# A change to a kernel

A Trainium2 kernel in Tile for eight cores. Each change is traced through the code before it is run; then its result is given, and at the end why.

## The inputs

From the reference program:

~~~python
D_MODEL = 1024
BATCH = 1
SEQ = 256
DEPTH = 1
N_MEM = 256
EPS = 1e-6
NEG = -1e30
ROPE_THETA = 10000.0
MOBA_HEADS = 8
MOBA_HD = 64
MOBA_WIDTH = MOBA_HEADS * MOBA_HD
MOBA_BLOCK = 256
MOBA_TOPK = 3
Q_CHUNK = 128
GMLP_GROUPS = 8
GMLP_GD = 64
GMLP_WIDTH = GMLP_GROUPS * GMLP_GD
GMLP_CHUNK = 128
N_BRANCH = 2
IN_COLS = 3 * MOBA_WIDTH + 2 * GMLP_WIDTH + N_BRANCH * D_MODEL
XA_HEADS = 4
XA_HD = 128
XA_WIDTH = XA_HEADS * XA_HD
PEER_HEADS = 8
PEER_NKEYS = 128
PEER_N = PEER_NKEYS * PEER_NKEYS
PEER_DQ = 256
PEER_TOPK = 16
PEER_TOK_CHUNK = 128
kernel_name = "moba_gmlp_gated_peer_hybrid"
_drawn_inputs = setup_float32
def setup_float32(seed: int = 0) -> dict:
    key = jax.random.key(0)
    ks = jax.random.split(key, 24)
    def nrm(k, shape, scale):
        return jax.random.normal(k, shape, jnp.float32) * scale
    def gain(k, shape):
        return 1.0 + 0.01 * jax.random.normal(k, shape, jnp.float32)
    return {
        "x": nrm(ks[0], (BATCH, SEQ, D_MODEL), 1.0),
        "mem": nrm(ks[1], (BATCH, N_MEM, D_MODEL), 1.0),
        "norm_mix_g": gain(ks[2], (DEPTH, D_MODEL)),
        "w_in": nrm(ks[3], (DEPTH, D_MODEL, IN_COLS), D_MODEL ** -0.5),
        "moba_w_proj": nrm(ks[4], (DEPTH, MOBA_WIDTH, D_MODEL), MOBA_WIDTH ** -0.5),
        "gmlp_norm_g": gain(ks[5], (DEPTH, GMLP_WIDTH)),
        "gmlp_w_s": nrm(ks[6], (DEPTH, GMLP_GROUPS, GMLP_CHUNK, GMLP_CHUNK), GMLP_CHUNK ** -0.5),
        "gmlp_b_s": 1.0 + 0.1 * jax.random.normal(ks[7], (DEPTH, GMLP_GROUPS, GMLP_CHUNK), jnp.float32),
        "gmlp_w_proj": nrm(ks[8], (DEPTH, GMLP_WIDTH, D_MODEL), GMLP_WIDTH ** -0.5),
        "w_out": nrm(ks[9], (DEPTH, D_MODEL, D_MODEL), D_MODEL ** -0.5),
        "norm_xa_g": gain(ks[10], (DEPTH, D_MODEL)),
        "norm_mem_g": gain(ks[11], (DEPTH, D_MODEL)),
        "xa_w_q": nrm(ks[12], (DEPTH, D_MODEL, XA_WIDTH), D_MODEL ** -0.5),
        "xa_w_kv": nrm(ks[13], (DEPTH, D_MODEL, 2 * XA_WIDTH), D_MODEL ** -0.5),
        "xa_w_o": nrm(ks[14], (DEPTH, XA_WIDTH, D_MODEL), XA_WIDTH ** -0.5),
        "norm_ffn_g": gain(ks[15], (DEPTH, D_MODEL)),
        "peer_w_q": nrm(ks[16], (DEPTH, D_MODEL, PEER_HEADS * PEER_DQ), D_MODEL ** -0.5),
        "peer_subkeys": nrm(ks[17], (DEPTH, PEER_HEADS, 2, PEER_NKEYS, PEER_DQ // 2), (PEER_DQ // 2) ** -0.5),
        "peer_w_down": nrm(ks[18], (DEPTH, PEER_N, D_MODEL), D_MODEL ** -0.5),
        "peer_w_up": nrm(ks[19], (DEPTH, PEER_N, D_MODEL), 0.3),
        "final_g": gain(ks[20], (D_MODEL,)),
    }
def setup_float32(seed=0):
    import zlib
    import numpy as np
    out = dict(_drawn_inputs(seed))
    spreads = {}
    factors = {'norm_mix_g': 4.807,
     'gmlp_norm_g': 7.836,
     'norm_xa_g': 8.0,
     'norm_mem_g': 8.0,
     'norm_ffn_g': 32.4,
     'final_g': 34.772}
    for name, (base, spread) in spreads.items():
        noise = np.random.default_rng([zlib.crc32(name.encode()), seed]).standard_normal(out[name].shape)
        drawn = base * np.exp(spread * noise) if base else spread * noise
        out[name] = __import__('jax').numpy.asarray(drawn.astype(out[name].dtype))
    for name, factor in factors.items():
        out[name] = (out[name] * factor).astype(out[name].dtype)
    return out
def setup_inputs():
    return {k: jnp.asarray(v).astype(jnp.bfloat16) for k, v in setup_float32(0).items()}
~~~

## The kernel

This version passes the check below. Parts that the changes do not touch are left out, as marked.

~~~python
import numpy as np
import concourse.bass as bass
from concourse import mybir
BF = mybir.dt.bfloat16
F16 = mybir.dt.float16
F32 = mybir.dt.float32
I32 = mybir.dt.int32
ALU = mybir.AluOpType
ACT = mybir.ActivationFunctionType
AX = mybir.AxisListType
C8 = ("core_a", "core_b", "hbm")
GROUPS = [list(range(8))]
EPS = 1e-6
DEBUG = False
WDB = 4
def input_shard_spec():
    return {
        "gmlp_norm_g": (None, C8),
        "gmlp_w_s": (None, C8, None, None),
        "gmlp_b_s": (None, C8, None),
        "xa_w_kv": (None, None, C8),
        "peer_w_q": (None, None, C8),
        "peer_subkeys": (None, C8, None, None, None),
        "peer_w_down": (None, C8, None),
        "peer_w_up": (None, C8, None),
    }
def kernel(tc, ins, outs):
    nc = tc.nc
    V, S, G, T, Y = nc.vector, nc.scalar, nc.gpsimd, nc.tensor, nc.sync
# ... lines 30 to 38 left out
    def sb(shape, dt, name, tag=None):
        p = late[0] or early
        return p.tile(shape, dt, name=name, tag=tag or name)
    def keep(shape, dt, name):
        return pool.tile(shape, dt, name=name, tag=name)
    def ps(shape, dt, name):
        return psp.tile(shape, dt, name=name, tag="b")
    def after(load, gate):
        tc.add_manual_dep(load.ins, gate.ins.name, mybir.DependencyInfo(
            mybir.DependencyClass.Sync, mybir.DependencyReason.DATA), reason="load order")
    def dump(name, ap, dt):
        if not DEBUG:
            return
        d = nc.dram_tensor("dbg_" + name, list(ap.shape), dt)
        Y.dma_start(out=d[tuple(slice(None) for _ in ap.shape)], in_=ap)
    pid_y = Y.partition_id()
    def const(arr, name):
        return nc.inline_tensor(np.ascontiguousarray(arr), name=name)
# ... lines 57 to 72 left out
    code = np.concatenate([(np.arange(8)[:, None] * 16 + np.arange(8)[None, :]).ravel(),
                           np.arange(8, 16), np.arange(8, 16) * 16])
# ... lines 75 to 87 left out
    queue = []
    def ld(out, in_, depth=3, gate=None):
        i = Y.dma_start(out=out, in_=in_)
        if len(queue) >= depth:
            after(i, queue[-depth])
        if gate is not None:
            after(i, gate)
        queue.append(i)
        return i
# ... lines 97 to 101 left out
    S.dma_start(out=eyeb[:], in_=c_eye[:, :])
    graw0 = sb([8, 128], BF, "graw0")
    S.dma_start(out=graw0[:], in_=ins["norm_mix_g"][0].rearrange("(k p) -> k p", p=128))
    graw = sb([32, 128], BF, "graw")
    wA = sb([128, 8, 320], BF, "wA")
    mem_sb = sb([128, 2, 1024], BF, "mem_sb", tag="x_sb")
    def load_wA(g):
        Y.dma_start(
            out=wA[:, :, 64 * g:64 * g + 64],
            in_=ins["w_in"][0][:, bass.ds(pid_y * 64 + 512 * g, 64)].rearrange("(k p) c -> p k c", p=128),
        )
# ... lines 113 to 116 left out
    for b in range(2):
        ld(wg[:, :, 128 * b:128 * b + 128],
           ins["w_in"][0][:, bass.ds(pid_y * 128 + 2560 + 1024 * b, 128)].rearrange("(k p) c -> p k c", p=128))
    for i, n in enumerate(("norm_xa_g", "norm_mem_g", "norm_ffn_g")):
        Y.dma_start(out=graw[8 * i:8 * i + 8, :], in_=ins[n][0].rearrange("(k p) -> k p", p=128))
    Y.dma_start(out=graw[24:25, :], in_=ins["gmlp_b_s"][0])
    Y.dma_start(out=mem_sb[:], in_=ins["mem"][0].rearrange("(j p) d -> p j d", p=128))
    Y.dma_start(out=cb[:], in_=c_b[:, :])
    ws = sb([128, 128], BF, "ws")
# ... lines 126 to 128 left out
    kvw = sb([128, 8, 128], BF, "kvw")
    ld(kvw[:], ins["xa_w_kv"][0].rearrange("(k p) c -> p k c", p=128))
    xo = sb([32, 1024], BF, "xo")
    wp = sb([128, 8, 1024], BF, "wp")
# ... lines 133 to 138 left out
    for i in range(2):
        for b in range(2):
            for r in range(2):
                o_ = (slice(4 * r, 4 * r + 4), slice(512 * i, 512 * i + 512))
                ld(wp[(slice(64 * b, 64 * b + 64),) + o_], wpv[b][(slice(None),) + o_])
    ld(xo[:], ins["x"][0][bass.ds(pid_y * 32, 32), :])
    wov = ins["w_out"][0].rearrange("(k p) n -> p k n", p=128)
    for i in range(8):
        ld(wo[:, i], wov[:, i])
    xaqv = ins["xa_w_q"][0].rearrange("(k p) n -> p k n", p=128)
    for i in range(4):
        ld(xaq[:, 2 * i:2 * i + 2], xaqv[:, 2 * i:2 * i + 2])
    xaov = ins["xa_w_o"][0].rearrange("(k p) n -> p k n", p=128)
    for i in range(4):
        ld(xao[:, i], xaov[:, i])
    wdT = keep([128, 16, 8, 128], BF, "wdT")
    wup = [keep([128, 8, 1024], BF, "wup0")]
    wuv = ins["peer_w_up"][0].rearrange("(j p) d -> p j d", p=128)
    wd_t = []
    def load_wd(j, **kw):
        t = wdp.tile([128, 1024], BF, name=f"wd{j}", tag="wd")
        ld(t[:], ins["peer_w_down"][0][128 * j:128 * j + 128, :], **kw)
        wd_t.append(t)
    for j in range(WDB):
        load_wd(j)
    ld(sk[:], ins["peer_subkeys"][0, 0].rearrange("a n d -> n a d"))
    ld(pq[:], ins["peer_w_q"][0].rearrange("(k p) n -> p k n", p=128))
    cu = keep([128, 336], I32, "cu")
    ld(cu[:], c_u[:, :])
    for i in range(4):
        ld(wup[0][:, i], wuv[:, i])
    wd_done = [0]
    tps = []
    def fold_T(n):
        for _ in range(n):
            j = wd_done[0]
            if j == 16:
                return
            wd_done[0] = j + 1
            tp = ps([128, 8, 128], BF, f"wdtp{j}")
            for k in range(8):
                T.transpose(tp[:, k, :], wd_t[j][:, 128 * k:128 * k + 128], eyeb[:])
            tps.append((j, tp))
            if j + WDB < 16:
                load_wd(j + WDB)
            if j == 3:
                for i in range(4, 8):
                    ld(wup[0][:, i], wuv[:, i])
    def fold_C(n, copy):
        for _ in range(n):
            if tps:
                j, tp = tps.pop(0)
                copy(wdT[:, j], tp[:])
    V.memset(onesf[:], 1.0)
    V.memset(mhalf[:], -0.5)
    epsc = keep([128, 1], F32, "epsc")
# ... lines 195 to 199 left out
    def warm(n):
        p = ps([128, 512], F32, "warm")
        for _ in range(n):
            T.matmul(p[:], dmy[:, 0:128], dmy[:], start=True, stop=True)
    ms_cm = tc.manual_schedule(engines={mybir.EngineType.PE, mybir.EngineType.Activation, mybir.EngineType.DVE})
    ms_cm.__enter__()
# ... lines 206 to 208 left out
    def gain_cols(raw, n, dst, name):
        p = ps([128, 32], BF, name)
        T.transpose(p[:, 0:n], raw[0:n, :], eyeb[0:n, 0:n])
        V.tensor_copy(dst[:, 0:n], p[:, 0:n])
    gain_cols(graw0, 8, gT0, "gp0")
    def rsqrt_small(ss, n, dim, name, parts=128):
        v = sb([parts, n], F32, name + "_v")
        V.tensor_scalar(v[:], ss, 1.0 / dim, EPS, ALU.mult, ALU.add)
        r = sb([parts, n], F32, name + "_r")
        G.tensor_tensor(r[:], v[:], mhalf[0:parts, 0:n], ALU.pow)
        return r
    def square_rows(src, j, ss, name):
        junk = sb([128, 1024], BF, name + "_junk", tag="junk")
        S.activation(junk[:], src[:, j, :], ACT.Square, accum_out=ss[:, j:j + 1])
    def gained(src, p2, hl, g_of, name):
        pt = ps([128, 2, 256], BF, f"{name}_pt{p2}")
        for i in range(2):
            for j in range(2):
                k = 2 * p2 + i
                T.transpose(pt[:, i, 128 * j:128 * j + 128], src[:, j, 128 * k:128 * k + 128], eyeb[:])
        for i in range(2):
            k = 2 * p2 + i
            S.activation(hl[0][:, k, :], pt[:, i, :], ACT.Copy, scale=g_of(k))
        for i in range(2):
            k = 2 * p2 + i
            V.scalar_tensor_tensor(hl[1][:, k, :], pt[:, i, :], g_of(k), hl[0][:, k, :], ALU.mult, ALU.subtract)
    def bcast_rows(r, name):
        p = ps([128, 256], F32, name + "_p")
        for j in range(2):
            dg = sb([128, 128], F32, f"{name}_d{j}", tag=f"dg{j}")
            V.tensor_scalar(dg[:], eyef[:], r[:, j:j + 1], None, ALU.mult)
            T.matmul(p[:, 128 * j:128 * j + 128], onesf[:], dg[:], start=True, stop=True)
        o = sb([128, 256], F32, name, tag="rows")
        V.tensor_copy(o[:], p[:])
        return o
    xg = [sb([128, 8, 256], BF, "x_h"), sb([128, 8, 256], BF, "x_l")]
    ssx = sb([128, 2], F32, "ssx")
    square_rows(x_sb, 0, ssx, "x")
    for p2 in range(4):
        gained(x_sb, p2, xg, lambda k: gT0[:, k:k + 1], "x")
        if p2 == 1:
            square_rows(x_sb, 1, ssx, "x")
            rx = rsqrt_small(ssx[:], 2, 1024, "x")
    V.tensor_copy(eyeh[:], eyeb[:])
    pg = [ps([128, 128], F32, f"pg{j}") for j in range(2)]
# ... lines 254 to 260 left out
    for j in range(2):
        t = sb([128, 128], F32, f"gug{j}")
        S.activation(t[:], pg[j][:], ACT.Gelu_apprx_tanh, scale=rx[:, j:j + 1])
        gug.append(t)
        jk = sb([128, 64], F32, f"ggj{j}")
        S.activation(jk[:], t[:, 64:128], ACT.Square, accum_out=ssg[:, j:j + 1])
    ssr = sb([128, 8, 2], F32, "ssr")
    with tc.collective(replica_groups=GROUPS, shared_outs=[ssr[:]], sems=1) as cc:
        inc = cc.remote_dma_broadcast_einops(ssr[:], ssg[:], remote_sem=cc.sems[0], repeat="R p f -> S p R f")
        cc.wait_inc(cc.sems[0], inc, acquire=[ssr[:]])
    S.activation(tdm[:], onesf[:, 0:1], ACT.Exp)
    csr = []
    for j in range(2):
        c = sb([128, 2, 32], F32, f"csr{j}")
        V.tensor_scalar(c[:], cst[:, j], rx[:, j:j + 1], None, ALU.mult)
        csr.append(c)
    pa = []
    for j in range(2):
        p = ps([128, 192], F32, f"pa{j}")
        n = 0
        for k in range(8):
            for hl in range(2):
                T.matmul(p[:], xg[hl][:, k, 128 * j:128 * j + 128], wA[:, k, 0:192], start=n == 0, stop=n == 15)
                n += 1
        pa.append(p)
        if j == 0:
            Rx = bcast_rows(rx, "Rx")
    qT = sb([128, 256], BF, "qT")
    kTh = sb([128, 256], BF, "kTh")
    kTl = sb([128, 256], BF, "kTl")
    vh, vl = [], []
    pks = []
    qks = []
    def rope1(j):
        q4 = pa[j][:, 0:128].rearrange("p (q c) -> p q c", c=32)
        ta = sb([128, 4, 32], F32, f"ropa{j}")
        tb = sb([128, 4, 32], F32, f"ropb{j}")
        V.tensor_tensor(ta[:], q4, csr[j][:, 0:1, :].to_broadcast([128, 4, 32]), ALU.mult)
        V.tensor_tensor(tb[:], q4, csr[j][:, 1:2, :].to_broadcast([128, 4, 32]), ALU.mult)
        qk = sb([128, 2, 2, 32], F32, f"qk{j}")
        ta4 = ta[:].rearrange("p (q h) c -> p q h c", h=2)
        tb4 = tb[:].rearrange("p (q h) c -> p q h c", h=2)
        V.tensor_tensor(qk[:, :, 0, :], ta4[:, :, 0, :], tb4[:, :, 1, :], ALU.subtract)
        V.tensor_tensor(qk[:, :, 1, :], ta4[:, :, 1, :], tb4[:, :, 0, :], ALU.add)
        qkf = qk[:].rearrange("p q h c -> p q (h c)")
        pk = sb([128, 3, 2, 64], BF, f"pk{j}")
        kb = qkf[:, 1:2, :].to_broadcast([128, 2, 64])
        S.copy(pk[:, 0, 0, :], qkf[:, 0, :])
        S.copy(pk[:, 1, :, :], kb)
        qks.append((qkf, kb, pk))
        h = sb([128, 64], BF, f"vh{j}")
        S.activation(h[:], pa[j][:, 128:192], ACT.Copy, scale=rx[:, j:j + 1])
        vh.append(h)
        pks.append(pk)
    def rope2(j):
        qkf, kb, pk = qks[j]
        V.tensor_tensor(pk[:, 0, 1, :], qkf[:, 0, :], pk[:, 0, 0, :], ALU.subtract)
        V.tensor_tensor(pk[:, 2, :, :], kb, pk[:, 1, :, :], ALU.subtract)
    def rope3(j):
        l = sb([128, 64], BF, f"vl{j}")
        V.scalar_tensor_tensor(l[:], pa[j][:, 128:192], rx[:, j:j + 1], vh[j][:], ALU.mult, ALU.subtract)
        vl.append(l)
    def flip(j):
        tp = ps([128, 3, 128], BF, f"qktp{j}")
        for i in range(3):
            T.transpose(tp[:, i, :], pks[j][:, i].rearrange("p a c -> p (a c)"), eyeb[:])
        for i, d in enumerate((qT, kTh, kTl)):
            V.tensor_copy(d[:, 128 * j:128 * j + 128], tp[:, i, :])
    def scores(j):
        n = 128 * (j + 1)
        sc = ps([128, 256], F32, f"sc{j}")
        T.matmul(sc[:, :n], eyeb[:], mask[:, j, :n], start=True, stop=False)
        T.matmul(sc[:, :n], qT[:, 128 * j:128 * j + 128], kTh[:, :n], start=False, stop=False)
        T.matmul(sc[:, :n], qT[:, 128 * j:128 * j + 128], kTl[:, :n], start=False, stop=True)
        nm = sb([128, 1], F32, f"nm{j}")
        V.tensor_reduce(nm[:], sc[:, :n], AX.X, ALU.max, negate=True)
        nms = sb([128, 1], F32, f"nms{j}")
        V.tensor_scalar(nms[:], nm[:], 0.125, None, ALU.mult)
        p16 = sb([128, 256], F16, f"p16{j}")
        sm = sb([128, 1], F32, f"sm{j}")
        S.activation(p16[:, :n], sc[:, :n], ACT.Exp, bias=nms[:], scale=0.125, accum_out=sm[:])
        return p16, sm
    ozp = [sb([128, 2, 128], BF, f"ozp{j}") for j in range(2)]
    oz = sb([128, 8, 2, 32], BF, "oz")
    pTs, ops_ = [], []
    def attend_t(j, p16):
        ptp = ps([128, 2, 128], F16, f"ptp{j}")
        for i in range(j + 1):
            T.transpose(ptp[:, i, :], p16[:, 128 * i:128 * i + 128], eyeh[:])
        pT = sb([128, 2, 128], F16, f"pT{j}")
        V.tensor_copy(pT[:, :j + 1], ptp[:, :j + 1])
        pTs.append(pT)
    def attend_a(j):
        pT = pTs[j]
        op = ps([128, 64], F32, f"op{j}")
        for i in range(j + 1):
            T.matmul(op[:], pT[:, i, :], vh[i][:], start=i == 0, stop=False)
            T.matmul(op[:], pT[:, i, :], vl[i][:], start=False, stop=i == j)
        ops_.append(op)
    def ship(j):
        tp = ps([128, 2, 128], BF, f"oztp{j}")
        for h in range(2):
            T.transpose(tp[:, h, :], ozp[j][:, h, :], eyeb[:])
        o_, i_ = oz[:, 4 * j:4 * j + 4].rearrange("p s h t -> p h s t"), tp[:].rearrange("p h (s t) -> p h s t", t=32)
        if j == 0:
            S.copy(o_, i_)
        else:
            V.tensor_copy(o_, i_)
    gp2 = {}
    def gates(b, ks):
        if b not in gp2:
            gp2[b] = ps([128, 256], F32, f"gate{b}")
        for k in ks:
            for hl in range(2):
                T.matmul(gp2[b][:], wg[:, k, 128 * b:128 * b + 128], xg[hl][:, k, :],
                         start=k == 0 and hl == 0, stop=k == 7 and hl == 1)
    mg = [sb([128, 8, 256], BF, "m_h"), sb([128, 8, 256], BF, "m_l")]
    ssm = sb([128, 2], F32, "ssm")
    def mem_pair(p2):
        gained(mem_sb, p2, mg, lambda k: gT[:, 8 + k:9 + k], "m")
    rope1(0)
    rope2(0)
    rope1(1)
    gates(0, range(4))
    flip(0)
    rope2(1)
    gates(0, range(4, 6))
    flip(1)
    gain_cols(graw, 25, gT, "gp")
    for j in range(2):
        square_rows(mem_sb, j, ssm, "m")
    ssum = sb([128, 2], F32, "ssum")
    V.tensor_reduce(ssum[:], ssr[:].rearrange("p r j -> p j r"), AX.X, ALU.add)
    rv = rsqrt_small(ssum[:], 2, 512, "rv")
    s0 = scores(0)
    s1 = scores(1)
    rope3(0)
    rope3(1)
    wtp = ps([128, 128], BF, "wtp")
    T.transpose(wtp[:], ws[:], eyeb[:])
# ... lines 401 to 404 left out
    vns = []
    vnh = [sb([128, 64], BF, f"vnh{j}") for j in range(2)]
    vnl = [sb([128, 64], BF, f"vnl{j}") for j in range(2)]
    for j in range(2):
        vn = sb([128, 64], F32, f"vn{j}")
        V.scalar_tensor_tensor(vn[:], gug[j][:, 64:128], rv[:, j:j + 1], gnb[:], ALU.mult, ALU.mult)
        S.copy(vnh[j][:], vn[:])
        vns.append(vn)
    attend_t(1, s1[0])
    for j in range(2):
        V.tensor_tensor(vnl[j][:], vns[j][:], vnh[j][:], ALU.subtract)
    attend_a(0)
    zps = []
    for j in range(2):
        zp = ps([128, 64], F32, f"zp{j}")
        T.matmul(zp[:], wmT[:], vnh[j][:], start=True, stop=False)
        T.matmul(zp[:], wmT[:], vnl[j][:], start=False, stop=True)
        zps.append(zp)
        if j == 0:
# ... lines 424 to 426 left out
    for j in range(2):
        zu = sb([128, 64], F32, f"zu{j}")
        V.scalar_tensor_tensor(zu[:], zps[j][:], gT[:, 24:25], gug[j][:, 0:64], ALU.add, ALU.mult)
        S.copy(ozp[j][:, 0, 64:128], zu[:])
        zus.append(zu)
    rss = []
# ... lines 433 to 437 left out
    for j in range(2):
        V.tensor_tensor(ozp[j][:, 1, 64:128], zus[j][:], ozp[j][:, 0, 64:128], ALU.subtract)
        V.scalar_tensor_tensor(ozp[j][:, 1, 0:64], ops_[j][:], rss[j][:], ozp[j][:, 0, 0:64], ALU.mult, ALU.subtract)
    for j in range(2):
        ship(j)
    rm = rsqrt_small(ssm[:], 2, 1024, "m")
    ozr = sb([128, 8, 64], BF, "ozr")
    with tc.collective(replica_groups=GROUPS, shared_outs=[ozr[:]], sems=1) as cc:
        inc = cc.remote_dma_broadcast_einops(
            ozr[:], oz[:].rearrange("p s h t -> p s (h t)"), remote_sem=cc.sems[0], rearrange="R p S f -> S p R f")
        cc.wait_inc(cc.sems[0], inc, acquire=[ozr[:]])
    sg = sb([128, 8, 2, 32], F32, "sg")
    def gate_out(b):
        gt = sb([128, 256], F32, f"gt{b}")
        V.tensor_tensor(gt[:], gp2[b][:], Rx[:], ALU.mult)
        S.activation(gt[:], gt[:], ACT.Tanh, scale=0.5)
        G.tensor_scalar(sg[:, :, b, :], gt[:].rearrange("p (s t) -> p s t", t=32), 0.5, 0.5, ALU.mult, ALU.add)
# ... lines 455 to 461 left out
    sgr = sb([128, 8, 64], F32, "sgr")
    with tc.collective(replica_groups=GROUPS, shared_outs=[sgr[:]], sems=1) as cc:
        inc = cc.remote_dma_broadcast_einops(
            sgr[:], sg[:].rearrange("p s b t -> p s (b t)"), remote_sem=cc.sems[0], rearrange="R p S f -> S p R f")
        cc.wait_inc(cc.sems[0], inc, acquire=[sgr[:]])
    kvp = ps([128, 256], F32, "kvp")
    def kv_part(ks):
        for k in ks:
            for hl in range(2):
                T.matmul(kvp[:], kvw[:, k, :], mg[hl][:, k, :], start=k == 0 and hl == 0, stop=k == 7 and hl == 1)
    xop = ps([128, 8, 32], BF, "xop")
    for k in range(8):
# ... lines 474 to 478 left out
    ys2 = []
    for hf in range(2):
        y = [ps([128, 4, 64], F32, f"y{b}{hf}") for b in range(2)]
        for c in range(4 * hf, 4 * hf + 4):
            for r in range(8):
                for b in range(2):
                    lo = 64 * b
                    T.matmul(y[b][:, c - 4 * hf, :], wp[lo:lo + 64, r, 128 * c:128 * c + 128],
                             ozr[lo:lo + 64, r, :], start=r == 0, stop=r == 7)
        ys2.append(y)
    kv_part(range(8))
    Rm = bcast_rows(rm, "Rm")
    kvf = sb([128, 256], F32, "kvf")
    V.tensor_tensor(kvf[:], kvp[:], Rm[:], ALU.mult)
    kvs = sb([128, 2, 256], BF, "kvs")
    S.copy(kvs[:, 0, :], kvf[:])
    V.tensor_tensor(kvs[:, 1, :], kvf[:], kvs[:, 0, :], ALU.subtract)
    kvr = sb([128, 8, 512], BF, "kvr")
    with tc.collective(replica_groups=GROUPS, shared_outs=[kvr[:]], sems=1) as cc:
        inc = cc.remote_dma_broadcast_einops(
            kvr[:], kvs[:].rearrange("p h m -> p (h m)"), remote_sem=cc.sems[0], repeat="R p f -> S p R f")
        cc.wait_inc(cc.sems[0], inc, acquire=[kvr[:]])
    kv4 = kvr[:].rearrange("p r (h m) -> p r h m", h=2)
    x1p = [ps([128, 8, 32], F32, f"x1p{hf}") for hf in range(2)]
    x1t = sb([128, 8, 32], F32, "x1t")
    for hf in range(2):
        mt_ = []
        cs_ = slice(4 * hf, 4 * hf + 4)
        for b in range(2):
            t = sb([128, 4, 2, 32], F32, f"mt{b}{hf}", tag=f"mt{b}")
            V.tensor_tensor(t[:], ys2[hf][b][:].rearrange("p c (h t) -> p c h t", h=2),
                            sg4[:, cs_, b:b + 1, :].to_broadcast([128, 4, 2, 32]), ALU.mult)
            mt_.append(t)
        V.tensor_tensor(mt_[0][:], mt_[0][:], mt_[1][:], ALU.add)
        mf = sb([128, 4, 32], F32, f"mf{hf}", tag="mf")
        V.tensor_tensor(mf[:], mt_[0][:, :, 0, :], mt_[0][:, :, 1, :], ALU.add)
        S.copy(mhl[:, cs_, 0, :], mf[:])
        V.tensor_tensor(mhl[:, cs_, 1, :], mf[:], mhl[:, cs_, 0, :], ALU.subtract)
        for nb in range(8):
            for c in range(4 * hf, 4 * hf + 4):
                for hl in range(2):
                    T.matmul(x1p[hf][:, nb], wo[:, c, 128 * nb:128 * nb + 128], mhl[:, c, hl, :],
                             start=c == 4 * hf and hl == 0, stop=c == 4 * hf + 3 and hl == 1)
    V.tensor_tensor(x1t[:], x1p[0][:], xoT[:], ALU.add)
    v16 = sb([128, 4, 256], F16, "v16")
    vtp = ps([128, 2, 4, 128], F16, "vtp")
    vm = sb([128, 2, 4, 128], F16, "vm")
    V.tensor_tensor(v16[:], kv4[:, 4:8, 0, :], kv4[:, 4:8, 1, :], ALU.add)
    for h in range(4):
        for mt in range(2):
            T.transpose(vtp[:, mt, h, :], v16[:, h, 128 * mt:128 * mt + 128], eyeh[:])
    fold_T(1)
    x1T = keep([128, 8, 32], F32, "x1T")
    xg2 = sb([128, 8, 32], F32, "xg2")
    h2 = sb([128, 8, 2, 32], BF, "h2")
    sq2 = sb([128, 8, 32], F32, "sq2")
    for hf in range(2):
        s_ = slice(4 * hf, 4 * hf + 4)
        V.tensor_tensor(x1T[:, s_], x1p[1][:, s_], x1t[:, s_], ALU.add)
        V.tensor_tensor(xg2[:, s_], x1T[:, s_],
                        gT[:, 4 * hf:4 + 4 * hf].unsqueeze(2).to_broadcast([128, 4, 32]), ALU.mult)
        S.copy(h2[:, s_, 0, :], xg2[:, s_])
        S.activation(sq2[:, s_], x1T[:, s_], ACT.Square)
    for hf in range(2):
        s_ = slice(4 * hf, 4 * hf + 4)
        V.tensor_tensor(h2[:, s_, 1, :], xg2[:, s_], h2[:, s_, 0, :], ALU.subtract)
    S.copy(vm[:], vtp[:])
    fold_C(1, S.copy)
    def rms_cols(sq, name):
        p = ps([32, 1], F32, name + "_p")
        for k in range(8):
            T.matmul(p[:], sq[:, k, :], onesf[:, 0:1], start=k == 0, stop=k == 7)
        return p
    def rsqrt_cols(p, name):
        r = rsqrt_small(p[:], 1, 1024, name, parts=32)
        dg = sb([32, 32], F32, name + "_dg")
        V.tensor_scalar(dg[:], eyef[0:32, 0:32], r[:], None, ALU.mult)
        o = ps([128, 32], F32, name + "_o")
        T.matmul(o[:], onesf[0:32, :], dg[:], start=True, stop=True)
        return o
    st2 = rms_cols(sq2, "st2")
# ... lines 560 to 571 left out
    q2 = sb([128, 2, 4, 32], BF, "q2")
    S.copy(q2[:, 0], q2t[:])
    V.tensor_tensor(q2[:, 1], q2t[:], q2[:, 0], ALU.subtract)
    fold_T(1)
    sc2 = ps([128, 256], F32, "sc2")
    for i, (l, m) in enumerate(((0, 0), (0, 1), (1, 0))):
        for h in range(4):
            T.matmul(sc2[32 * h:32 * h + 32, :], q2[:, l, h, :], kv4[:, h, m, :],
                     start=i == 0, stop=i == 2, tile_position=(0, 32 * h))
    fold_T(2)
    nm2 = sb([128, 1], F32, "nm2")
    V.tensor_reduce(nm2[:], sc2[:], AX.X, ALU.max, negate=True)
    SC2 = 128.0 ** -0.5
    nms2 = sb([128, 1], F32, "nms2")
    V.tensor_scalar(nms2[:], nm2[:], SC2, None, ALU.mult)
    e2 = sb([128, 256], F32, "e2")
    sm2 = sb([128, 1], F32, "sm2")
    S.activation(e2[:], sc2[:], ACT.Exp, bias=nms2[:], scale=SC2, accum_out=sm2[:])
    fold_C(3, S.copy)
    rs2 = sb([128, 1], F32, "rs2")
    V.reciprocal(rs2[:], sm2[:])
    p2 = sb([128, 256], F16, "p2")
    V.tensor_scalar(p2[:], e2[:], rs2[:], None, ALU.mult)
    p2p = ps([128, 2, 128], F16, "p2p")
    for mt in range(2):
        T.transpose(p2p[:, mt, :], p2[:, 128 * mt:128 * mt + 128], eyeh[:])
    fold_T(1)
    p2T = sb([128, 2, 128], F16, "p2T")
    V.tensor_copy(p2T[:], p2p[:])
# ... lines 601 to 605 left out
    V.tensor_copy(o2T[:], o2p[:])
    fold_C(1, S.copy)
    x2T = keep([128, 8, 32], F32, "x2T")
    xg3 = sb([128, 8, 32], F32, "xg3", tag="xg2")
    sq3 = sb([128, 8, 32], F32, "sq3", tag="sq2")
    for hf in range(2):
        s_ = slice(4 * hf, 4 * hf + 4)
        x2p = ps([128, 4, 32], F32, f"x2p{hf}")
        for nb in range(4 * hf, 4 * hf + 4):
            for h in range(4):
                T.matmul(x2p[:, nb - 4 * hf], xao[:, h, 128 * nb:128 * nb + 128], o2T[:, h],
                         start=h == 0, stop=h == 3)
        V.tensor_tensor(x2T[:, s_], x2p[:], x1T[:, s_], ALU.add)
        S.activation(sq3[:, s_], x2T[:, s_], ACT.Square)
        V.tensor_tensor(xg3[:, s_], x2T[:, s_],
                        gT[:, 16 + 4 * hf:20 + 4 * hf].unsqueeze(2).to_broadcast([128, 4, 32]), ALU.mult)
    st3 = rms_cols(sq3, "st3")
    fold_T(1)
    r3 = rsqrt_cols(st3, "st3")
    fold_C(1, S.copy)
    h3 = keep([128, 8, 32], F16, "h3")
    V.tensor_tensor(h3[:], xg3[:], r3[:].unsqueeze(1).to_broadcast([128, 8, 32]), ALU.mult)
    h3r = keep([128, 8, 256], F16, "h3r")
    with tc.collective(replica_groups=GROUPS, shared_outs=[h3r[:]], sems=1) as cc:
        inc = cc.remote_dma_broadcast_einops(
            h3r[:], h3[:].rearrange("p k t -> p (k t)"), remote_sem=cc.sems[0], repeat="R p f -> S p R f")
        cc.wait_inc(cc.sems[0], inc, acquire=[h3r[:]])
        h3_sent = cc.last_trigger
    sel = keep([128, 16], BF, "sel")
    with nc.allow_low_precision("sum of one-hot rows"):
        V.tensor_reduce(sel[:], eyeb[:].rearrange("p (r t) -> p t r", t=16), AX.X, ALU.add)
    skp = ps([128, 2, 128], BF, "skp")
    for a in range(2):
        T.transpose(skp[:, a, :], sk[:, a, :], eyeb[:])
    skT = keep([128, 2, 128], BF, "skT")
    V.tensor_copy(skT[:], skp[:])
    fold_T(4)
    fold_C(1, S.copy)
    fold_C(1, V.tensor_copy)
    fold_C(1, S.copy)
    fold_C(1, V.tensor_copy)
    h3k = h3r[:].rearrange("p r (k t) -> p k r t", t=32)
    pa_cm.__exit__(None, None, None)
    pc_cm = tc.sbuf_pool(name="late", bufs=1, reuse_waits="tile")
    late[0] = pc_cm.__enter__()
    iota = sb([128, 128, 16], BF, "iota")
    ld(iota[:], c_iota[:, :, :])
    wup.append(sb([128, 8, 1024], BF, "wup1"))
    def load_late():
        for i in range(8, 16):
            ld(wup[1][:, i % 8], wuv[:, i], gate=h3_sent)
        ld(gfb[:], ins["final_g"][:].partition_broadcast(16))
    gfb = sb([16, 1024], BF, "gfb")
    sps = []
    for tt in range(2):
        q3T = sb([128, 2, 128], F16, f"q3T{tt}")
        for a in range(2):
            qp = ps([128, 128], F32, f"q3p{tt}{a}")
            for k in range(8):
                T.matmul(qp[:], pq[:, k, 128 * a:128 * a + 128], h3k[:, k, :, 16 * tt:16 * tt + 16],
                         start=k == 0, stop=k == 7)
            (S.copy if tt else V.tensor_copy)(q3T[:, a], qp[:])
        sp = ps([128, 2, 128], F32, f"sp{tt}")
        for a in range(2):
            T.matmul(sp[:, a, :], q3T[:, a, :], skT[:, a, :], start=True, stop=True)
        sps.append(sp)
    act = sb([128, 16, 256], BF, "act")
    aps = {}
    def experts(*js):
        for j in js:
            while wd_done[0] <= j:
                fold_T(1)
                fold_C(1, S.copy)
            if j % 2 == 0:
                aps[j // 2] = ps([128, 2, 256], F32, f"ap{j // 2}")
            for k in range(8):
                T.matmul(aps[j // 2][:, j % 2, :], wdT[:, j, k, :], h3k[:, k], start=k == 0, stop=k == 7)
    def gelu(j2):
        S.activation(act[:, 2 * j2:2 * j2 + 2, :], aps[j2][:], ACT.Gelu_apprx_tanh)
# ... lines 685 to 687 left out
    def route():
# ... lines 689 to 730 left out
        for t in two:
            S.activation(ew[:, t], cv[:, t], ACT.Exp, bias=ncv[:, t:t + 1], accum_out=es[:, t:t + 1])
        ab = sb([128, 2, 2, 16], I32, "ab")
        V.tensor_scalar(ab[:, :, 0, :], cv[:].bitcast(I32), 4, 15, ALU.logical_shift_right, ALU.bitwise_and)
# ... lines 735 to 750 left out
        V.tensor_tensor(pay[:, :, 2], ew[:], rw[:].unsqueeze(2).to_broadcast([128, 2, 16]), ALU.mult)
        with nc.allow_low_precision("one term of each sum is not zero"):
            for t in two:
                V.tensor_reduce(pay[:, t, 0:2], em[:, 2 * t:2 * t + 2], AX.X, ALU.add)
        yield pay
    def post(pay):
        pp = ps([96, 128], BF, "pp")
        T.transpose(pp[:], pay[:].rearrange("p u c k -> p (u c k)"), eyeb[:])
        pT = sb([96, 128], BF, "payT")
        V.tensor_copy(pT[:], pp[:])
        with tc.collective(replica_groups=GROUPS, shared_outs=[rT[:]], sems=1) as cc:
            inc = cc.remote_dma_broadcast_einops(
                rT[:].rearrange("p u c t -> p (u c) t"), pT[:], remote_sem=cc.sems[0],
                rearrange="R (c k) (S t) -> S (R k) c t", sizes=dict(k=16, t=16))
            cc.wait_inc(cc.sems[0], inc, acquire=[rT[:]])
    gr = [sb([128, 8, 256], BF, f"gr{t}") for t in range(2)]
    ohs = {}
    def onehots(tt):
        E1 = sb([128, 128, 16], BF, f"E1{tt}")
        E2 = sb([128, 128, 16], BF, f"E2{tt}")
        V.tensor_tensor(E2[:], iota[:], rT[:, tt, 1:2, :].to_broadcast([128, 128, 16]), ALU.is_equal)
        V.tensor_tensor(E1[:], iota[:], rT[:, tt, 0:1, :].to_broadcast([128, 128, 16]), ALU.is_equal)
        V.tensor_tensor(E1[:], E1[:], rT[:, tt, 2:3, :].to_broadcast([128, 128, 16]), ALU.mult)
        ohs[tt] = (E1, E2)
    def table(tt, copies):
        E1, E2 = ohs[tt]
        gs = sb([128, 8, 16, 16], BF, f"gs{tt}")
        for q in range(4):
            gq = ps([128, 4, 128], F32, f"gq{tt}{q}")
            for i in range(4):
                t = 4 * q + i
                T.matmul(gq[:, i, :], E2[:, :, t], E1[:, :, t], start=True, stop=True)
            copies[q](gs[:, :, :, 4 * q:4 * q + 4].rearrange("p s j t -> p t (s j)"), gq[:])
        with tc.collective(replica_groups=GROUPS, shared_outs=[gr[tt][:]], sems=1) as cc:
            inc = cc.remote_dma_broadcast_einops(
                gr[tt][:], gs[:].rearrange("p s j t -> p s (j t)"), remote_sem=cc.sems[0],
                rearrange="R p S f -> S p R f")
            cc.wait_inc(cc.sems[0], inc, acquire=[gr[tt][:]])
    rt = route()
    next(rt)
    for j in range(5):
        if j < 3:
            fold_T(2)
            fold_C(2, S.copy)
        experts(j)
    load_late()
    post(next(rt))
    onehots(0)
    onehots(1)
    experts(5)
    for j2 in range(3):
        gelu(j2)
    for j2 in range(3, 6):
        experts(2 * j2, 2 * j2 + 1)
        gelu(j2)
    table(0, [S.copy] * 4)
    experts(12, 13)
    gelu(6)
    table(1, [S.copy, V.tensor_copy, S.copy, V.tensor_copy])
    experts(14, 15)
    gelu(7)
    act4 = act[:].rearrange("p j (r t) -> p j r t", t=32)
# ... lines 813 to 815 left out
    for tt in range(2):
# ... lines 817 to 822 left out
    x2hl = sb([32, 2, 1024], BF, "x2hl")
    for dh in range(2):
        p = ps([32, 512], F32, f"x2tm{dh}")
        for d4 in range(4):
            T.transpose(p[:, 128 * d4:128 * d4 + 128], x2T[:, 4 * dh + d4, :], eyef)
        s_ = slice(512 * dh, 512 * dh + 512)
        S.copy(x2hl[:, 0, s_], p[:])
        V.tensor_tensor(x2hl[:, 1, s_], p[:], x2hl[:, 0, s_], ALU.subtract)
    yss = [sb([128, 1024], BF, f"ys{t}") for t in range(2)]
    yrs = [sb([128, 1024], BF, f"yr{t}") for t in range(2)]
    def up(tt, dh):
        yp = ps([128, 512], F32, f"yp{tt}{dh}")
        for j in range(16):
            T.matmul(yp[:], gas[tt][:, j].rearrange("p r t -> p (r t)"),
                     wup[j // 8][:, j % 8, 512 * dh:512 * dh + 512], start=j == 0, stop=j == 15)
        if dh == 0:
            S.copy(yss[tt][:, 0:512], yp[:])
        else:
            V.tensor_copy(yss[tt][:, 512:768], yp[:, 0:256])
            S.copy(yss[tt][:, 768:1024], yp[:, 256:512])
    def swap(tt):
        with tc.collective(replica_groups=GROUPS, shared_outs=[yrs[tt][:]], sems=1) as cc:
            inc = cc.remote_dma_broadcast_einops(
                yrs[tt][:], yss[tt][:], remote_sem=cc.sems[0], rearrange="R (S t) f -> S (R t) f", sizes=dict(t=16))
            cc.wait_inc(cc.sems[0], inc, acquire=[yrs[tt][:]])
    x3s = {}
    def own(tt):
        x3s[tt] = [ps([16, 512], F32, f"x3{tt}{dh}") for dh in range(2)]
        for dh in range(2):
            for i in range(2):
                T.matmul(x3s[tt][dh][:], eyeb[0:32, 16 * tt:16 * tt + 16], x2hl[:, i, 512 * dh:512 * dh + 512],
                         start=i == 0, stop=False)
    def final(tt):
        x3 = x3s[tt]
        ssf = sb([16, 2], F32, f"ssf{tt}")
        fj = sb([16, 512], F32, f"fj{tt}", tag="fj")
        xf = sb([16, 2, 512], F32, f"xf{tt}", tag="xf")
        for dh in range(2):
            T.matmul(x3[dh][:], sel[:], yrs[tt][:, 512 * dh:512 * dh + 512], start=False, stop=True)
        for dh in range(2):
            S.activation(fj[:], x3[dh][:], ACT.Square, accum_out=ssf[:, dh:dh + 1])
        ssf1 = sb([16, 1], F32, f"ssf1{tt}")
        V.tensor_tensor(xf[:, 1], x3[1][:], gfb[:, 512:1024], ALU.mult)
        V.tensor_tensor(ssf1[:], ssf[:, 0:1], ssf[:, 1:2], ALU.add)
        rf = rsqrt_small(ssf1[:], 1, 1024, f"rf{tt}", parts=16)
        V.tensor_tensor(xf[:, 0], x3[0][:], gfb[:, 0:512], ALU.mult)
        of = sb([16, 1024], BF, f"of{tt}")
        V.tensor_scalar(of[:, 0:512], xf[:, 0], rf[:], None, ALU.mult)
        S.activation(of[:, 512:1024], xf[:, 1], ACT.Copy, scale=rf[:])
        with tc.collective(replica_groups=GROUPS, shared_outs=[og[tt][:]], sems=1) as cc:
            inc = cc.remote_dma_broadcast_einops(og[tt][:], of[:], remote_sem=cc.sems[0], repeat="R p f -> S p R f")
            cc.wait_inc(cc.sems[0], inc, acquire=[og[tt][:]])
        Y.dma_start(out=ov[tt], in_=og[tt][:])
    up(0, 0)
    up(0, 1)
    swap(0)
    own(0)
    up(1, 0)
    final(0)
    own(1)
    up(1, 1)
    swap(1)
    final(1)
    ms_cm.__exit__(None, None, None)
    pc_cm.__exit__(None, None, None)
    wd_cm.__exit__(None, None, None)
    ps_cm.__exit__(None, None, None)
    pool_cm.__exit__(None, None, None)
~~~

## The check

Each version is built for the chip and then run in the instruction-level simulator with its race detector on. The run must end, and the outputs must be finite and agree with the reference within bounds. A version can fail by a data race, a semaphore race, a deadlock, NaN or inf, wrong values, a read of memory that it has not written, or a refusal by the build. The simulator fills memory that was never written with NaN and refuses most reads of bytes that still belong to an earlier tile. Tile gives a tile its slot at its first write; tiles of one tag take their slots in the order in which the code first writes them, while other ready work may be reordered; a deadlock over slots is found when the kernel is built. The race detector takes semaphore waits and drains, with what follows from them, as order. Queue order serves between TensorE's matmuls and transposes, except in the row-tile case below; on another engine it does not order a compute instruction's write after an earlier compute instruction's read, whatever the distance. It also counts as data races, when nothing orders them, two engines on one PSUM bank and 32-partition quadrant, reads included; two matmuls from different row tiles of one tiling mode into one bank and quadrant; and two Pool instructions in which different Q7 cores both read or both write the same 16 partitions, the cores being counted from each operand's start partition. A wait on an engine's compute instruction covers its earlier compute instructions. Most reads of SBUF or PSUM bytes last written under another tensor's name are refused, padding included.

## Change 1, to the kernel above

~~~diff
--- before.py
+++ after.py
@@ -165,8 +165,6 @@
     ld(pq[:], ins["peer_w_q"][0].rearrange("(k p) n -> p k n", p=128))
     cu = keep([128, 336], I32, "cu")
     ld(cu[:], c_u[:, :])
-    for i in range(4):
-        ld(wup[0][:, i], wuv[:, i])
     wd_done = [0]
     tps = []
     def fold_T(n):
@@ -182,7 +180,7 @@
             if j + WDB < 16:
                 load_wd(j + WDB)
             if j == 3:
-                for i in range(4, 8):
+                for i in range(8):
                     ld(wup[0][:, i], wuv[:, i])
     def fold_C(n, copy):
         for _ in range(n):
@@ -232,14 +230,14 @@
         for i in range(2):
             k = 2 * p2 + i
             V.scalar_tensor_tensor(hl[1][:, k, :], pt[:, i, :], g_of(k), hl[0][:, k, :], ALU.mult, ALU.subtract)
-    def bcast_rows(r, name):
+    def bcast_rows(r, name, copy=None):
         p = ps([128, 256], F32, name + "_p")
         for j in range(2):
             dg = sb([128, 128], F32, f"{name}_d{j}", tag=f"dg{j}")
             V.tensor_scalar(dg[:], eyef[:], r[:, j:j + 1], None, ALU.mult)
             T.matmul(p[:, 128 * j:128 * j + 128], onesf[:], dg[:], start=True, stop=True)
         o = sb([128, 256], F32, name, tag="rows")
-        V.tensor_copy(o[:], p[:])
+        (copy or V.tensor_copy)(o[:], p[:])
         return o
     xg = [sb([128, 8, 256], BF, "x_h"), sb([128, 8, 256], BF, "x_l")]
     ssx = sb([128, 2], F32, "ssx")
@@ -283,8 +281,6 @@
                 T.matmul(p[:], xg[hl][:, k, 128 * j:128 * j + 128], wA[:, k, 0:192], start=n == 0, stop=n == 15)
                 n += 1
         pa.append(p)
-        if j == 0:
-            Rx = bcast_rows(rx, "Rx")
     qT = sb([128, 256], BF, "qT")
     kTh = sb([128, 256], BF, "kTh")
     kTl = sb([128, 256], BF, "kTl")
@@ -381,14 +377,14 @@
     rope1(0)
     rope2(0)
     rope1(1)
+    Rx = bcast_rows(rx, "Rx", S.copy)
     gates(0, range(4))
     flip(0)
     rope2(1)
     gates(0, range(4, 6))
     flip(1)
     gain_cols(graw, 25, gT, "gp")
-    for j in range(2):
-        square_rows(mem_sb, j, ssm, "m")
+    square_rows(mem_sb, 0, ssm, "m")
     ssum = sb([128, 2], F32, "ssum")
     V.tensor_reduce(ssum[:], ssr[:].rearrange("p r j -> p j r"), AX.X, ALU.add)
     rv = rsqrt_small(ssum[:], 2, 512, "rv")
@@ -411,6 +407,7 @@
         S.copy(vnh[j][:], vn[:])
         vns.append(vn)
     attend_t(1, s1[0])
+    square_rows(mem_sb, 1, ssm, "m")
     for j in range(2):
         V.tensor_tensor(vnl[j][:], vns[j][:], vnh[j][:], ALU.subtract)
     attend_a(0)
@@ -488,17 +485,6 @@
         ys2.append(y)
     kv_part(range(8))
     Rm = bcast_rows(rm, "Rm")
-    kvf = sb([128, 256], F32, "kvf")
-    V.tensor_tensor(kvf[:], kvp[:], Rm[:], ALU.mult)
-    kvs = sb([128, 2, 256], BF, "kvs")
-    S.copy(kvs[:, 0, :], kvf[:])
-    V.tensor_tensor(kvs[:, 1, :], kvf[:], kvs[:, 0, :], ALU.subtract)
-    kvr = sb([128, 8, 512], BF, "kvr")
-    with tc.collective(replica_groups=GROUPS, shared_outs=[kvr[:]], sems=1) as cc:
-        inc = cc.remote_dma_broadcast_einops(
-            kvr[:], kvs[:].rearrange("p h m -> p (h m)"), remote_sem=cc.sems[0], repeat="R p f -> S p R f")
-        cc.wait_inc(cc.sems[0], inc, acquire=[kvr[:]])
-    kv4 = kvr[:].rearrange("p r (h m) -> p r h m", h=2)
     x1p = [ps([128, 8, 32], F32, f"x1p{hf}") for hf in range(2)]
     x1t = sb([128, 8, 32], F32, "x1t")
     for hf in range(2):
@@ -514,6 +500,18 @@
         V.tensor_tensor(mf[:], mt_[0][:, :, 0, :], mt_[0][:, :, 1, :], ALU.add)
         S.copy(mhl[:, cs_, 0, :], mf[:])
         V.tensor_tensor(mhl[:, cs_, 1, :], mf[:], mhl[:, cs_, 0, :], ALU.subtract)
+        if hf == 0:
+            kvf = sb([128, 256], F32, "kvf")
+            V.tensor_tensor(kvf[:], kvp[:], Rm[:], ALU.mult)
+            kvs = sb([128, 2, 256], BF, "kvs")
+            S.copy(kvs[:, 0, :], kvf[:])
+            V.tensor_tensor(kvs[:, 1, :], kvf[:], kvs[:, 0, :], ALU.subtract)
+            kvr = sb([128, 8, 512], BF, "kvr")
+            with tc.collective(replica_groups=GROUPS, shared_outs=[kvr[:]], sems=1) as cc:
+                inc = cc.remote_dma_broadcast_einops(
+                    kvr[:], kvs[:].rearrange("p h m -> p (h m)"), remote_sem=cc.sems[0], repeat="R p f -> S p R f")
+                cc.wait_inc(cc.sems[0], inc, acquire=[kvr[:]])
+            kv4 = kvr[:].rearrange("p r (h m) -> p r h m", h=2)
         for nb in range(8):
             for c in range(4 * hf, 4 * hf + 4):
                 for hl in range(2):
@@ -527,7 +525,6 @@
     for h in range(4):
         for mt in range(2):
             T.transpose(vtp[:, mt, h, :], v16[:, h, 128 * mt:128 * mt + 128], eyeh[:])
-    fold_T(1)
     x1T = keep([128, 8, 32], F32, "x1T")
     xg2 = sb([128, 8, 32], F32, "xg2")
     h2 = sb([128, 8, 2, 32], BF, "h2")
@@ -543,7 +540,6 @@
         s_ = slice(4 * hf, 4 * hf + 4)
         V.tensor_tensor(h2[:, s_, 1, :], xg2[:, s_], h2[:, s_, 0, :], ALU.subtract)
     S.copy(vm[:], vtp[:])
-    fold_C(1, S.copy)
     def rms_cols(sq, name):
         p = ps([32, 1], F32, name + "_p")
         for k in range(8):
@@ -587,7 +583,7 @@
     e2 = sb([128, 256], F32, "e2")
     sm2 = sb([128, 1], F32, "sm2")
     S.activation(e2[:], sc2[:], ACT.Exp, bias=nms2[:], scale=SC2, accum_out=sm2[:])
-    fold_C(3, S.copy)
+    fold_C(2, S.copy)
     rs2 = sb([128, 1], F32, "rs2")
     V.reciprocal(rs2[:], sm2[:])
     p2 = sb([128, 256], F16, "p2")
@@ -653,7 +649,7 @@
     wup.append(sb([128, 8, 1024], BF, "wup1"))
     def load_late():
         for i in range(8, 16):
-            ld(wup[1][:, i % 8], wuv[:, i], gate=h3_sent)
+            ld(wup[1][:, i % 8], wuv[:, i], depth=1 if i == 8 else 3)
         ld(gfb[:], ins["final_g"][:].partition_broadcast(16))
     gfb = sb([16, 1024], BF, "gfb")
     sps = []
@@ -788,13 +784,15 @@
             cc.wait_inc(cc.sems[0], inc, acquire=[gr[tt][:]])
     rt = route()
     next(rt)
-    for j in range(5):
-        if j < 3:
-            fold_T(2)
-            fold_C(2, S.copy)
+    for j in range(2):
+        fold_T(2)
+        fold_C(2, S.copy)
         experts(j)
+    experts(2, 3, 4)
+    post(next(rt))
+    fold_T(16 - wd_done[0])
+    fold_C(len(tps), S.copy)
     load_late()
-    post(next(rt))
     onehots(0)
     onehots(1)
     experts(5)
@@ -829,22 +827,20 @@
         S.copy(x2hl[:, 0, s_], p[:])
         V.tensor_tensor(x2hl[:, 1, s_], p[:], x2hl[:, 0, s_], ALU.subtract)
     yss = [sb([128, 1024], BF, f"ys{t}") for t in range(2)]
-    yrs = [sb([128, 1024], BF, f"yr{t}") for t in range(2)]
+    yrs = [[sb([128, 512], BF, f"yr{t}{h}") for h in range(2)] for t in range(2)]
     def up(tt, dh):
         yp = ps([128, 512], F32, f"yp{tt}{dh}")
         for j in range(16):
             T.matmul(yp[:], gas[tt][:, j].rearrange("p r t -> p (r t)"),
                      wup[j // 8][:, j % 8, 512 * dh:512 * dh + 512], start=j == 0, stop=j == 15)
-        if dh == 0:
-            S.copy(yss[tt][:, 0:512], yp[:])
-        else:
-            V.tensor_copy(yss[tt][:, 512:768], yp[:, 0:256])
-            S.copy(yss[tt][:, 768:1024], yp[:, 256:512])
-    def swap(tt):
-        with tc.collective(replica_groups=GROUPS, shared_outs=[yrs[tt][:]], sems=1) as cc:
+        (V.tensor_copy if dh else S.copy)(yss[tt][:, 512 * dh:512 * dh + 512], yp[:])
+    def swap(tt, dh):
+        o_ = yrs[tt][dh]
+        with tc.collective(replica_groups=GROUPS, shared_outs=[o_[:]], sems=1) as cc:
             inc = cc.remote_dma_broadcast_einops(
-                yrs[tt][:], yss[tt][:], remote_sem=cc.sems[0], rearrange="R (S t) f -> S (R t) f", sizes=dict(t=16))
-            cc.wait_inc(cc.sems[0], inc, acquire=[yrs[tt][:]])
+                o_[:], yss[tt][:, 512 * dh:512 * dh + 512], remote_sem=cc.sems[0],
+                rearrange="R (S t) f -> S (R t) f", sizes=dict(t=16))
+            cc.wait_inc(cc.sems[0], inc, acquire=[o_[:]])
     x3s = {}
     def own(tt):
         x3s[tt] = [ps([16, 512], F32, f"x3{tt}{dh}") for dh in range(2)]
@@ -852,20 +848,21 @@
             for i in range(2):
                 T.matmul(x3s[tt][dh][:], eyeb[0:32, 16 * tt:16 * tt + 16], x2hl[:, i, 512 * dh:512 * dh + 512],
                          start=i == 0, stop=False)
+    parts = {}
+    def half(tt, dh):
+        if dh == 0:
+            parts[tt] = (sb([16, 2], F32, f"ssf{tt}"), sb([16, 2, 512], F32, f"xf{tt}", tag="xf"))
+        ssf, xf = parts[tt]
+        x3 = x3s[tt][dh]
+        T.matmul(x3[:], sel[:], yrs[tt][dh][:], start=False, stop=True)
+        fj = sb([16, 512], F32, f"fj{tt}{dh}", tag="fj")
+        S.activation(fj[:], x3[:], ACT.Square, accum_out=ssf[:, dh:dh + 1])
+        V.tensor_tensor(xf[:, dh], x3[:], gfb[:, 512 * dh:512 * dh + 512], ALU.mult)
     def final(tt):
-        x3 = x3s[tt]
-        ssf = sb([16, 2], F32, f"ssf{tt}")
-        fj = sb([16, 512], F32, f"fj{tt}", tag="fj")
-        xf = sb([16, 2, 512], F32, f"xf{tt}", tag="xf")
-        for dh in range(2):
-            T.matmul(x3[dh][:], sel[:], yrs[tt][:, 512 * dh:512 * dh + 512], start=False, stop=True)
-        for dh in range(2):
-            S.activation(fj[:], x3[dh][:], ACT.Square, accum_out=ssf[:, dh:dh + 1])
+        ssf, xf = parts[tt]
         ssf1 = sb([16, 1], F32, f"ssf1{tt}")
-        V.tensor_tensor(xf[:, 1], x3[1][:], gfb[:, 512:1024], ALU.mult)
         V.tensor_tensor(ssf1[:], ssf[:, 0:1], ssf[:, 1:2], ALU.add)
         rf = rsqrt_small(ssf1[:], 1, 1024, f"rf{tt}", parts=16)
-        V.tensor_tensor(xf[:, 0], x3[0][:], gfb[:, 0:512], ALU.mult)
         of = sb([16, 1024], BF, f"of{tt}")
         V.tensor_scalar(of[:, 0:512], xf[:, 0], rf[:], None, ALU.mult)
         S.activation(of[:, 512:1024], xf[:, 1], ACT.Copy, scale=rf[:])
@@ -874,14 +871,20 @@
             cc.wait_inc(cc.sems[0], inc, acquire=[og[tt][:]])
         Y.dma_start(out=ov[tt], in_=og[tt][:])
     up(0, 0)
+    swap(0, 0)
     up(0, 1)
-    swap(0)
+    swap(0, 1)
     own(0)
     up(1, 0)
+    swap(1, 0)
+    half(0, 0)
+    half(0, 1)
     final(0)
     own(1)
     up(1, 1)
-    swap(1)
+    swap(1, 1)
+    half(1, 0)
+    half(1, 1)
     final(1)
     ms_cm.__exit__(None, None, None)
     pc_cm.__exit__(None, None, None)
~~~

### Trace

1. Hunks in order.
 - `wup[0]` tiles 0..3 move from the prologue into `fold_T`'s `j == 3` branch (`for i in range(8)`).
 - `bcast_rows` gains `copy`. The `Rx` call moves after `rope1(1)` with `S.copy` (PSUM tag "b", SBUF tags `dg0`, `dg1`, `rows`).
 - `square_rows(mem_sb, 1, ...)` moves after `attend_t(1, ...)` (`ssm` column 1, tag `junk`).
 - The `kvf`/`kvs`/`kvr` block moves into the `hf == 0` trip.
 - One `fold_T(1)`/`fold_C(1)` pair is dropped, and `fold_C(3)` becomes 2.
 - `load_late` loses `gate=h3_sent` and uses `depth=1` for i == 8.
 - The tail folds are re-split around `post`.
 - `yrs` becomes four [128,512] tiles, `swap` works per half, and `half` is new.

2. `Rx`. Does anything read it before its new place? Its printed reader is `gate_out`: `V.tensor_tensor(gt[:], gp2[b][:], Rx[:], ALU.mult)`, defined after the `ozr` collective. `S.copy` of a PSUM fp32 tile to SBUF is legal, since ScalarE reads PSUM. The chain is V rope1(1), V dg0, PE matmul 0, V dg1, PE matmul 1, S copy. S has only pk and vh copies of rope1(0) and rope1(1) in front, which need V and pa. PE has only the pa matmuls in front, which do not depend on `Rx`. No cycle forms. `Rx_p` is read out inside the function, so it is dead in program order before `gate0` is written. `Rm` takes tag `rows` and the `dg` tags only after the gates.

3. `ssm`. `square_rows` j=0 and j=1 both stand before `rm = rsqrt_small(ssm[:], 2, ...)`, which follows the `ship` calls. Both columns are written by then. The `junk` tile is never read; its reuse is S after S. `mem_sb` needs only its load. Nothing here opens a hole.

4. Key/value block. Are the names defined where used? `kv4` is bound on trip hf = 0 and first printed use is `v16`, after the loop. `kvp` and `Rm` precede the loop. V order on trip 0: mt, mt, add, mf, mhl low, kvf, kvs low. S order: mhl high, then kvs[:,0]. Each S copy waits on an earlier V result, and V's mhl low waits on the S copy before it, so progress is linear. PSUM banks: y00, y10, y01, y11, kvp, Rm_p, of which Rm_p is copied out at once; `x1p0` is first written after kvf in the code. That is at most five lasting tiles plus x1p0 and whatever was already there, and no more than before, since kvp ends before x1p0 starts. The collective has no consumer before `v16`, so PE can run hf = 0 and hf = 1 while it travels.

5. Fold accounting. Old printed `fold_T` sum: 1+1+2+1+1+4 = 10, plus 3·2 = 16, so the omitted lines need none. New: 1+2+1+1+4 = 9.
 Copies: T3, C2 leaves wdtp2; T1, C1 leaves wdtp3; T1, C1 leaves wdtp4; T4 then C4 leaves wdtp8. Trip j=0: T makes 9 and 10, C removes 8 and 9. Trip j=1: T makes 11 and 12, C removes 10 and 11, leaving 12. `experts(2, 3, 4)` needs wdT[2..4], copied long before. `fold_T(16 - wd_done[0])` is fold_T(3), giving 13..15; `len(tps)` is evaluated once as 4; `fold_C(4)` empties the list. The copy count is 2+1+1+4+2+2+4 = 16. `experts(5)` onward reads only copied blocks, so no unwritten `wdT` is read.

6. Do the lagging tiles exhaust PSUM? The pool's count is in an omitted line; the space has 8 banks. At `fold_T(4)`: wdtp4..8 are 5, with skp already copied and st3_o consumed by `h3`. After `experts(4)`: ap0..ap2 (not yet read by `gelu`), wdtp12, and sp0, sp1 if route has not finished with them: 6, plus pp = 7. After `post`, pp is copied by V. If route has released the sp tiles, fold_T(3) brings ap0..2 + wdtp12..15 = 7. `route` is partly omitted, but it must have consumed the scores before yielding `pay`. All releases stand earlier in program order than the next first write, so seven of eight fits.

7. Does PE at `fold_T(3)` wait on something behind it? PE waits for `pp`'s input `pay` from V, whose S exponentials come before the S fold copies. `wd13`..`wd15` were requested at j = 9, 10, 11 when slots j freed by transposes. Nothing in their loads needs `post`. Closed by `if j + WDB < 16: load_wd(j + WDB)`.

8. `wup1` without the `h3_sent` gate. Could the DMA land on early-pool bytes still in use? The late pool has `reuse_waits="tile"`, and `iota` is loaded into the same pool with no gate. Moreover queue[-1] at i = 8 is the wd15 load (j = 11); that load reuses wd11's slot, so it waits on PE transposes of wd11, issued after `experts(0)` whose matmuls read `h3k`. The wait on PE covers PE's earlier instructions, so h3 has arrived before. i = 9 with depth 3 waits on wd14, and i = 11 waits on wup1's i = 8. All dependencies point backwards. `gfb` is assigned before `load_late()` is called. In place of the removed gate this chain still puts these loads behind h3's arrival.

9. `wup0`. All eight slices load at j == 3, in `keep` storage with no earlier owner named; j = 3 occurs in the fold after p2p. First read is `up(0, 0)`, later in code, with a tracked dependency. The eight tiles cover indices 0..7, so no slice is lost.

10. Split swap. Shapes: source `yss[tt][:, 512*dh:...]` is [128,512]; `(S t)` with t = 16 gives 8·16; destination is [128,512]. Each half has its own tile and its own `cc.sems[0]`. The send of columns 0..511 and the V write of 512..1023 touch disjoint bytes. Does the G order hang? `swap(1, 0)` needs up(1,0), which PE runs before half(0,·); it does not need `final(0)`, whose G power may stand behind its wait. `swap(1, 1)` needs up(1,1), after own(1) and half(0,·), fed by swap(0,·) already sent. Every core runs the same sequence, and in it each `swap` stands ahead of the `half` that reads its tile, so no cross-core cycle appears.

11. `half`. x3 accumulation: `own` uses `start=i == 0, stop=False`, and `half` adds with `start=False, stop=True`. Each x3 is [16,512] fp32, one full bank, so no other group's start clears its bits; this matches the PSUM page of the Trainium skill. S and V both read x3[dh], one bank and quadrant; Tile's bank tracker serialises the two engines. `ssf` columns 0 and 1 are both written before `ssf1`. `fj{tt}{dh}` are unread tiles under one tag, rewritten by S in order. `xf1` is first written in half(1,0), after final(0)'s reads in both V and S code order. Tail tiles: yp00, yp01, x300, x301, yp10, x310, x311, yp11; x300 and x301 end before own(1). The order on PE matches the old one.

12. Weighing. No data, slot or order fault survived. The riskiest new access is the DMA into `wup[1]` without its gate, closed by `reuse_waits="tile"` and by `depth=1 if i == 8`. What remains is the extra PSUM tile held across the partly omitted `route`, counted at seven of eight, and semaphores for the two additional collectives, allocated by the builder. The forecast is a pass.

Verdict before the run: it passes the check (chance of passing: 82 in 100).

### Result

The version passed the check.

## Why change 1 passed

A near version read memory that it had not written, or went out of bounds:

~~~text
concourse.bass_interp.WorkerFailure: Worker process crashed during simulation: 1 (exit code 1), 2 (exit code 1), 3 (exit code 1), 4 (exit code 1), 5 (exit code 1), 6 (exit code 1), 7 (exit code 1), 8 (exit code 1)
Worker 1 raised RuntimeError: Attempt to read data for sbuf tensor wdT_178 (id: 28) accessed memory that's uninitialized
(The other workers' errors are in this exception's `raised`, and on stderr.)
~~~

From that version to this one:

~~~diff
--- before.py
+++ after.py
@@ -791,6 +791,6 @@
     experts(2, 3, 4)
     post(next(rt))
-    fold_T(2)
-    fold_C(2, S.copy)
+    fold_T(16 - wd_done[0])
+    fold_C(len(tps), S.copy)
     load_late()
     onehots(0)
~~~

`experts(j)` guards only transposes: `while wd_done[0] <= j:` says nothing about whether the copy into `wdT[:, j]` has been issued. The safety of `experts(5)` onward therefore rests on `tps` being empty first.

The printed folds leave `wd_done` at 13 after the two-trip loop, with block 12 still in `tps`. The passing lines, `fold_T(16 - wd_done[0])` and `fold_C(len(tps), S.copy)`, transpose 13, 14 and 15, then copy 12 to 15. All 16 blocks of `wdT` are written before the later `experts` calls.

The near version had `fold_T(2)` and `fold_C(2, S.copy)`. That transposes 13 and 14, copies 12 and 13, and leaves 14 waiting with `wd_done` at 15. `experts(14, 15)` then finds 15 > 14, skips its loop, and its matmul reads `wdT[:, 14]`, which nothing has written. For j = 15 the loop transposes 15 but its single `fold_C` pops 14, so 15 is read unwritten too.

The message names `wdT_178` and no block; block 14 as the first is likely. The deciding rule comes from the code: a `wdT` block exists only once its `fold_C` copy is issued ahead of the reader. The message confirms the read of unwritten memory.

On a chip. No chip run of this version is shown, and a pass in the simulator leaves that open.

The trace in hindsight. Step 5 decided it: its ledger leaves block 12 queued, then T3 and C4 empty the list, and 2+1+1+4+2+2+4 = 16 copies. The recount agrees. The step did not say that the `while` in `experts` tests `wd_done` rather than the copies, which is why the count must come out exactly. The closing step named the ungated `wup[1]` load as riskiest; the near version shows the fold ledger was nearer to failure. Steps 6 and 8 leaned on the omitted `route`, the unseen PSUM pool count and on `reuse_waits="tile"`; the build, where a deadlock over slots is found, settles the doubts of step 6, and the pass settles the rest for the simulator only.

To carry over. When a change re-divides paired transpose and copy calls that share a queue, count both to the last block, and check whether the consumer's guard tests the transpose or the copy.
